# A change to a kernel

A Trainium2 kernel in raw Bass. Each change is traced through the code before it is run; then its result is given, and at the end why.

## The inputs

From the reference program:

~~~python
D_MODEL = 1024
BATCH = 1
SEQ = 512
DEPTH = 2
DEC_BATCH = 1
DEC_SEQ = 64
PAST_LEN = 256
CHUNK = 64
Q_BLOCK = 128
H_A = 8
HD_A = 64
W_A = H_A * HD_A
H_B = 8
HD_B = 64
W_B = H_B * HD_B
H_IDX = 8
D_IDX = 64
MAX_SELECT = 256
N_BUCKETS = 32
MAX_DISTANCE = 128
LN_EPS = 1e-5
ALPHA = (2 * DEPTH) ** 0.25
BETA = (8 * DEPTH) ** -0.25
SB_SCALE = HD_A ** -0.5
ATT_SCALE = HD_B ** -0.5
SPLIT_SIZES = (W_A, W_A, W_A, W_A, W_B, HD_B, HD_B, W_B, H_IDX * D_IDX, D_IDX, H_IDX, D_MODEL, D_MODEL)
D_IN = 4 * W_A + 2 * W_B + 2 * HD_B + H_IDX * D_IDX + D_IDX + H_IDX + 2 * D_MODEL
kernel_name = 'stickbreak_dsa_hybrid_stream_step'
_drawn_inputs = setup_inputs
def setup_inputs(seed: int = 0) -> dict:
    key = jax.random.key(seed)
    ks = jax.random.split(key, 18)
    nrm = jax.random.normal
    f32 = jnp.float32
    col_scale = jnp.concatenate([jnp.full((n,), s, f32) for n, s in zip(
        SPLIT_SIZES, (1.0, 1.0, BETA, 1.0, 1.0, 1.0, BETA, 1.0, 1.0, 1.0, 1.0, 1.0, 1.0))])
    return {
        'x_prompt': nrm(ks[0], (BATCH, SEQ, D_MODEL), f32),
        'x_sample': nrm(ks[1], (DEC_BATCH, DEC_SEQ, D_MODEL), f32),
        'cache_sb_k': nrm(ks[2], (DEPTH, DEC_BATCH, PAST_LEN, H_A, HD_A), f32),
        'cache_sb_v': BETA * nrm(ks[3], (DEPTH, DEC_BATCH, PAST_LEN, H_A, HD_A), f32),
        'cache_dsa_k': nrm(ks[4], (DEPTH, DEC_BATCH, PAST_LEN, HD_B), f32),
        'cache_dsa_v': BETA * nrm(ks[5], (DEPTH, DEC_BATCH, PAST_LEN, HD_B), f32),
        'cache_idx_k': nrm(ks[6], (DEPTH, DEC_BATCH, PAST_LEN, D_IDX), f32),
        'ln_in_g': 1.0 + 0.02 * nrm(ks[7], (D_MODEL,), f32),
        'ln_in_b': 0.02 * nrm(ks[8], (D_MODEL,), f32),
        'w_in': nrm(ks[9], (DEPTH, D_MODEL, D_IN), f32) * (D_MODEL ** -0.5) * col_scale,
        'b_in': 0.02 * nrm(ks[10], (DEPTH, D_IN), f32),
        'w_proj_a': nrm(ks[11], (DEPTH, W_A, D_MODEL), f32) * (W_A ** -0.5),
        'w_proj_b': nrm(ks[12], (DEPTH, W_B, D_MODEL), f32) * (W_B ** -0.5),
        'w_out': nrm(ks[13], (DEPTH, D_MODEL, D_MODEL), f32) * (D_MODEL ** -0.5) * BETA,
        'ln_g': 1.0 + 0.02 * nrm(ks[14], (DEPTH, D_MODEL), f32),
        'ln_b': 0.02 * nrm(ks[15], (DEPTH, D_MODEL), f32),
        'rel_bias': 0.2 * nrm(ks[16], (N_BUCKETS, H_B), f32),
    }
def setup_inputs(seed=0):
    import zlib
    import numpy as np
    out = dict(_drawn_inputs(seed))
    spreads = {}
    factors = {'cache_sb_k': 8.0,
     'cache_sb_v': 8.0,
     'cache_dsa_k': 5.506,
     'cache_dsa_v': 4.447,
     'cache_idx_k': 4.958,
     'ln_in_g': 2.79,
     'ln_in_b': 2.923,
     'w_proj_b': 3.886,
     'rel_bias': 8.0}
    for name, (base, spread) in spreads.items():
        noise = np.random.default_rng([zlib.crc32(name.encode()), seed]).standard_normal(out[name].shape)
        drawn = base * np.exp(spread * noise) if base else spread * noise
        out[name] = __import__('jax').numpy.asarray(drawn.astype(out[name].dtype))
    for name, factor in factors.items():
        out[name] = (out[name] * factor).astype(out[name].dtype)
    return out
~~~

## The kernel

This version passes the check below. Parts that the changes do not touch are left out, as marked.

~~~python
import numpy as np
import concourse.bass as bass
from concourse import mybir
from contextlib import ExitStack
D = 1024
DEPTH = 2
SEQ = 512
DEC = 64
PAST = 256
TOK = DEC + SEQ
KEYS = PAST + TOK
NH = 8
# ... lines 13 to 16 left out
ALPHA = (2 * DEPTH) ** 0.25
# ... lines 18 to 22 left out
HALF = TOK // 2
# ... lines 24 to 40 left out
UNITS = ([("KI", 0)] + [("QI", m) for m in range(4)] + [("KV", 0)]
# ... lines 42 to 45 left out
U = {x: n for n, x in enumerate(UNITS)}
N_WO = U[("WO", 0)]
N_G = U[("GB", 0)]
# ... lines 49 to 54 left out
assert NC % 2 == 0 and NU % 2 == 0
FIRST_UNIT = [sum(c[2] for c in CHUNKS[:n]) for n in range(NC + 1)]
DMAS = [2 if c[0] == "PR" else 1 for c in CHUNKS]
SLOT_DMAS = [sum(DMAS[n] for n in range(s, NC, 2)) for s in range(2)]
# ... lines 59 to 65 stand in the diff
NG = GROUP[-1] + 2
assert NG % 2 == 0
SUMS = ("A21+A22", "S1-A11", "A12-S2", "A11-A21")
# ... lines 69 to 75 stand in the diff
QUARTERS += [("WO", q, i) for q in range(4) for i in range(2)]
# ... lines 77 to 95 stand in the diff
def groups_through(u):
    return GROUP[u] + (2 if UNITS[u][0] == "PR" else 1)
def act_evacs(u):
    return sum(1 for k, _ in UNITS[:u] if k not in ("PR", "GA", "GB"))
N_EV = act_evacs(N_WO)
BIAS_COL = {"QA": 0, "KA": 4, "VA": 8, "GA": 12, "QB": 16, "KV": 20, "GB": 21, "QI": 25, "KI": 29, "RA": 30, "RB": 38}
NBIAS = 46
TILES = [(128 * i, 128) for i in range(4)] + [(SEQ, DEC)]
# ... lines 104 to 118 left out
    at = sum(128 * (j + 1) for j in range(i))
# ... lines 120 to 129 left out
A_UNITS = 8
Y_ORDER = [4, 5, 6, 7, 0, 1, 2, 3]
# ... lines 132 to 139 left out
def build(nc, A, outs):
# ... lines 141 to 147 left out
    with ctx:
        def sb(name, shape, dt):
            return ctx.enter_context(nc.sbuf_tensor(name, shape, dt))
        def sem(name):
            return ctx.enter_context(nc.semaphore(name))
# ... lines 153 to 158 left out
        xT_hi = sb("xT_hi", [128, K8, TOK], f32r)
# ... lines 160 to 163 left out
        qy = sb("qy", [128, 8, TOK], f32)
# ... lines 165 to 169 left out
        before = sb("before", [128, 640], bf16)
# ... lines 171 to 197 left out
        with ExitStack() as layout:
            layout.enter_context(nc.sbuf_tensor("below_keys", [128, PAIRS * SEQ + PAIRS * 2 * DEC + PAIRS * KEYS + 7 * W], f32))
            kb_hi, kb_lo, ki_hi, ki_lo = (layout.enter_context(nc.sbuf_tensor(n, [128, KEYS], f32r))
                                          for n in ("kb_hi", "kb_lo", "ki_hi", "ki_lo"))
        with ExitStack() as layout:
            wo_hi = layout.enter_context(nc.sbuf_tensor("wo_hi", [128, 4, 1024], f32r))
# ... lines 204 to 211 stand in the diff
            n = int(np.prod(shape))
            assert at + n <= REGION, (at, n)
            v = attn[:, at:at + n]
            if len(shape) == 2:
# ... lines 216 to 253 left out
        ps = ctx.enter_context(nc.psum_tensor("ps", [128, 8, 512], f32))
# ... lines 255 to 287 left out
        s_grp = sem("dense_group_done")
        s_ev = sem("dense_evacuated")
# ... lines 290 to 338 left out
        s_ylo_v = sem("last_y_low_parts_by_vector")
        s_ylo = sem("y_lo_ready")
        s_mul = sem("merge_step")
        s_mhi = sem("merged_hi_ready")
        s_mlo = sem("merged_lo_ready")
        s_qhi_w = sem("weight_quarter_hi_ready")
        s_qlo_w = sem("weight_quarter_lo_ready")
        s_qdone = sem("weight_quarter_used")
        s_whi = sem("second_w_out_hi_ready")
        s_wlo = sem("second_w_out_lo_ready")
        s_wsum = sem("weight_sums_ready")
        s_tf = sem("token_sum_steps")
        s_th = sem("token_sum_hi_ready")
        s_st = sem("block_products_combined")
# ... lines 353 to 358 stand in the diff
        s_spare = sem("sqrt_table_loaded")
        s_rstd = sem("rstd_ready")
        s_scaled = sem("x_times_g")
# ... lines 362 to 387 left out
        def unit_views(u):
            kind, _ = UNITS[u]
            c = CHUNK_OF[u]
            at = u - FIRST_UNIT[c]
            k8 = raw[c % 2][:, :].rearrange("p (k c) -> p k c", k=8)
# ... lines 393 to 399 stand in the diff
                src = k8[:, :, 128 * at:128 * at + cols]
                dst = [x[u % 2][:, :].rearrange("p (k c) -> p k c", k=8)[:, :, 0:cols] for x in (w_hi, w_lo)]
            return src, dst[0], dst[1]
        t3 = stage[:, :, :].rearrange("p a n -> p (a n)")[:, 0:4 * HALF].rearrange("p (k n) -> p k n", k=4)
        t24 = x_nat[:, :, :].rearrange("p a n -> p (a n)")[:, 12 * HALF:16 * HALF].rearrange("p (k n) -> p k n", k=4)
# ... lines 405 to 410 left out
        def quarter_views(Q):
            kind, n, i = QUARTERS[Q]
            cols = slice(512 * (Q % 2), 512 * (Q % 2) + 512)
            hi, lo = (x[Q % 4 // 2][:, cols] for x in (w_hi, w_lo))
# ... lines 415 to 417 left out
            hi, lo = (x.rearrange("p (k c) -> p k c", k=4) for x in (hi, lo))
# ... lines 419 to 424 left out
        def sig_slot(kind, m):
            return (4 if (m // 2) % 2 else 0) + (2 if kind == "RB" else 0) + m % 2
        def y_row(i):
            return 4 + i if i < 4 else i - 4
        def y_head(act, L, i):
            if i == Y_ORDER[0]:
                act.wait_ge(s_va_st, L * 32 + 32)
            act.wait_ge(s_gate, L * 8 + Y_ORDER.index(i) + 1)
# ... lines 433 to 503 left out
        def _(pe):
            mm = nc.tensor.matmul
# ... lines 506 to 531 left out
            def x_transpose(L, t):
                t0, n = TILES[t]
                for kk in range(2):
# ... lines 535 to 538 left out
                    elif L:
                        pe.wait_ge(s_res, (L - 1) * 10 + i + 1)
# ... lines 541 to 545 left out
            for L in range(DEPTH):
                def wait_evacuated(g):
                    if g >= 2:
                        u = max(n for n in range(T0) if GROUP[n] <= g - 2)
                        if UNITS[u][0] == "PR":
                            pe.wait_ge(s_mul, L * 16 + 2 * UNITS[u][1] + g - 2 - GROUP[u] + 1)
                        else:
                            pe.wait_ge(s_ev, L * N_EV + act_evacs(u) + (UNITS[u][0] not in ("GA", "GB")))
                def product(g, stationary, moving, rows_out, bank=None):
                    n = len(stationary)
                    for half in range(2):
                        out = ps[0:rows_out, (2 * (g % 2) if bank is None else bank) + half, 0:HALF]
                        for k in range(n):
                            (ah, al), (bh, bl) = stationary[k], moving[k]
                            for i, (a, b) in enumerate(((ah, bh), (ah, bl), (al, bh))):
                                last = mm(out, a, b[:, HALF * half:HALF * (half + 1)],
                                          start=(k == 0 and i == 0), stop=(k == n - 1 and i == 2))
                    last.then_inc(s_grp, 1)
                def dense(u):
                    kind, m = UNITS[u]
                    pe.wait_ge(s_lo, L * T0 + u + 2)
                    _, hi, lo = unit_views(u)
                    st = [(hi[:, k, :], lo[:, k, :]) for k in range(8)]
                    if kind == "PR":
# ... lines 570 to 581 stand in the diff
                            for i, (a, b) in enumerate(((hi, xT_hi), (hi, xT_lo), (lo, xT_hi))):
                                last = mm(out, a[:, k, :], b[:, k, QI_AT:TOK], start=(k == 0 and i == 0),
                                          stop=(k == 7 and i == 2))
                        last.then_inc(s_grp, 1)
                        return
                    mv = [(xT_hi[:, k, :], xT_lo[:, k, :]) for k in range(8)]
                    product(GROUP[u], st, mv, HD + NH if kind == "KI" else 128)
                def front(u, half):
                    if half == 0:
                        pe.wait_ge(s_lo, L * T0 + u + 2)
# ... lines 592 to 594 left out
                    if L:
                        pe.wait_ge(s_res, L * 10 - (2 if u == 0 else 0))
                    _, hi, lo = unit_views(u)
# ... lines 598 to 605 left out
                    if half:
                        last.then_inc(s_grp, 1)
# ... lines 608 to 622 left out
                pe.wait_ge(s_ev, L * N_EV + 1)
# ... lines 624 to 658 left out
                def dense_with_scores(u, s):
# ... lines 660 to 662 left out
                    _, hi, lo = unit_views(u)
# ... lines 664 to 744 left out
                def qa_group(n, ks):
# ... lines 746 to 755 left out
                    _, hi, lo = unit_views(u)
# ... lines 757 to 781 left out
                def stick_transpose(p):
# ... lines 783 to 789 left out
                    for hh in range(2):
                        for i, at, nk in A_TILES[c]:
                            for b in range(i + 1):
                                src = (256 if c == 2 else 512) * hh + at + 128 * b
                                bank, dst = (2, src) if c == 2 else (2 + hh, at + 128 * b)
# ... lines 795 to 825 left out
                def dense_half(n):
                    u = N_G + n // 2
                    if n % 2 == 0:
                        pe.wait_ge(s_lo, L * T0 + u + 2)
# ... lines 830 to 833 left out
                    _, hi, lo = unit_views(u)
# ... lines 835 to 839 left out
                    last.then_inc(s_grp if n % 2 else s_gd, 1)
                pe.wait_ge(s_ev, L * N_EV + act_evacs(N_QA))
# ... lines 842 to 869 left out
                stick_values(NP - 1)
                for u in range(N_G + A_UNITS, T0):
                    dense(u)
# ... lines 873 to 879 stand in the diff
                        pe.wait_ge(s_mul, L * 16 + 2 * n + i // 2 + 1)
                    elif i == 0:
                        pe.wait_ge(s_c11, L * N_PAIR + pair_of(kind, n) + 1)
                    else:
                        pe.wait_ge(s_st, L * 7 * N_PAIR + 7 * pair_of(kind, n) + (0, 2, 6, 4, 5, 7)[i])
                first, second = slice(0, 4), slice(4, 8)
# ... lines 886 to 890 left out
                def quarter_product(Q, out, moving, go_on=False):
                    pe.wait_ge(s_qlo_w, L * NQ + Q + 1)
                    _, hi, lo = quarter_views(Q)
                    bh, bl = moving
                    for k in range(4):
                        for i, (a, b) in enumerate(((hi, bh), (hi, bl), (lo, bh))):
                            last = mm(out, a[:, k, :], b[:, k, :], start=(k == 0 and i == 0 and not go_on),
                                      stop=(k == 3 and i == 2), skip_group_check=True)
                    return last
                def pair_products(kind, J):
                    for i in range(7):
                        if i == 2:
# ... lines 903 to 911 stand in the diff
                def merge_products(m):
                    for i in range(2):
                        for half in range(2):
                            cols = slice(HALF * half, HALF * half + HALF)
                            bank_free("PR", m, 2 * i + half)
# ... lines 917 to 923 stand in the diff
                    merge_products(2 * J + 1)
                def out_products(u, t, bank, first, last_k):
# ... lines 926 to 931 stand in the diff
                                      start=(first and k == 0 and i == 0), stop=(last_k and k == 1 and i == 2),
                                      skip_group_check=True)
                        if t == 4 and u < N_WO + 3:
                            last.then_inc(s_qdone, 1)
                    return last
                for q in range(4):
                    pe.wait_ge(s_qlo_w, L * NQ + Q_WO + 2 * q + 2)
                    pe.wait_ge(s_mlo, L * 8 + 2 * q + 2)
                    for t in range(5):
                        if q == 0 and t % 2 == 0:
                            pe.wait_ge(s_mul, L * 16 + 13 + t // 2)
                        last = out_products(N_WO + q, t, (4, 5, 6, 7, 0)[t], q == 0, q == 3)
                        if q == 3:
                            last.then_inc(s_wo, 1)
                for t in range(5):
                    if t < 2:
                        pe.wait_ge(s_mul, L * 16 + 16)
                    elif t >= 3:
                        pe.wait_ge(s_res, L * 10 + 3 + t)
# ... lines 951 to 958 left out
        def _(act):
            act_f = nc.scalar.activation
            def head_of(L, u):
# ... lines 962 to 967 left out
                elif u < T0:
                    act.wait_ge(s_grp, L * NG + groups_through(u - 2))
                else:
                    act.wait_ge(s_qdone, L * N_USED + Q_WO)
                src, hi, _ = unit_views(u)
                act_f(hi, src, ACT.Copy).then_inc(s_hi if u < T0 else s_whi, 1)
# ... lines 974 to 1048 left out
            for L in range(DEPTH):
                def head(u):
                    head_of(L, u)
                def evacuate(u):
# ... lines 1053 to 1057 left out
                    bank = 2 * (g % 2)
# ... lines 1059 to 1157 left out
                def token_major(j):
# ... lines 1159 to 1161 left out
                    if kind == "KV":
                        dst = kv_nat[:, 0:5, :]
                    elif kind == "KA":
                        dst = stage[:, m % 2, :].rearrange("p (t n) -> p t n", t=5)
# ... lines 1166 to 1169 left out
                    else:
                        if m == 0:
                            act.wait_ge(s_acc, L * NH * N_IDX + NH * N_IDX)
                        dst = v_a[:, 0:5, 128 * m:128 * m + 128]
# ... lines 1174 to 1267 left out
                def quarter_head(Q):
                    kind, n, i = QUARTERS[Q]
                    c = CHUNK_OF[U[(kind, 2 * n if kind in ("RA", "RB") else n)]]
                    if i == 0 and (kind in ("RA", "RB") or n % 2 == 0):
                        act.wait_ge(s_arr[c % 2], L * 16 * SLOT_DMAS[c % 2] + 16 * arrived_at(c))
                    if kind in ("RA", "RB") and ST_LEFT[i][0] == "S":
                        made = (1, 2, 4, 3)[int(ST_LEFT[i][1]) - 1]
                        act.wait_ge(s_wsum, L * 4 * N_PAIR + 4 * pair_of(kind, n) + made)
                    if Q < 4:
                        act.wait_ge(s_grp, L * NG + groups_through(T0 - 2 + Q // 2))
                    else:
                        act.wait_ge(s_qdone, L * N_USED + Q - 3)
                    src, hi, _ = quarter_views(Q)
                    act_f(hi, src, ACT.Copy).then_inc(s_qhi_w, 1)
                def token_sum_hi(dst, src, made):
                    act.wait_ge(s_tf, L * 14 + made)
                    act_f(dst, src, ACT.Copy).then_inc(s_th, 1)
                def merged_hi(m):
                    act.wait_ge(s_pr, L * 8 + m + 1)
                    act_f(late_m_hi[:, m, :], qy[:, sig_slot("RA", m), :], ACT.Copy).then_inc(s_mhi, 1)
                def pair_sigmoids(kind, J, next_quarters):
                    P = pair_of(kind, J)
                    q0 = L * N_USED + QAT[(kind, J, 0)]
                    slot = [qy[:, sig_slot(kind, 2 * J + n), :] for n in range(2)]
# ... lines 1292 to 1302 stand in the diff
                        quarter_head(next_quarters[i])
                        if i == 4:
                            act.wait_ge(s_st, L * 7 * N_PAIR + 7 * P + 4)
                            act_f(slot[0][:, HALF:TOK], slot[0][:, HALF:TOK], ACT.Sigmoid,
                                  bias=bias[:, col[0]:col[0] + 1]).then_inc(s_ev, 1)
                    act.wait_ge(s_st, L * 7 * N_PAIR + 7 * P + 7)
                    act_f(slot[1], slot[1], ACT.Sigmoid, bias=bias[:, col[1]:col[1] + 1]).then_inc(s_ev, 1)
                for n, u in enumerate(range(N_G + A_UNITS, N_G + A_UNITS + 3)):
                    evacuate(u)
# ... lines 1312 to 1331 stand in the diff
                    for m in (2 * J, 2 * J + 1):
                        q = QAT[("PR", m, 0)]
                        quarter_head(q + 4)
                        quarter_head(q + 5)
                        merged_hi(m)
# ... lines 1337 to 1344 left out
        def _(dve):
# ... lines 1346 to 1350 left out
            v.memset(x_nat[DEC:128, 4, :], 0.0).then_inc(s_const_b, 1)
            def layer_norm(L, t):
# ... lines 1353 to 1357 left out
                v.scalar_tensor_tensor(row, row, mean_var[:, t, 0:1], gb[:, 0, :], ALU.subtract,
                                       ALU.mult).then_inc(s_scaled, 1)
# ... lines 1360 to 1363 left out
                for half, signal in ((slice(0, 512), s_x0), (slice(512, D), s_x)):
                    v.scalar_tensor_tensor(x_nat[:, t, half], x_nat[:, t, half], rstd[:, t:t + 1], gb[:, 1, half],
                                           ALU.mult, ALU.add).then_inc(signal, 1)
            def x_rest(L, t):
                t0, n = TILES[t]
                for kk in range(2):
# ... lines 1370 to 1372 left out
                    v.tensor_tensor(xT_lo[:, 4 * kk:4 * kk + 4, t0:t0 + n],
                                    ps[:, 4 + i % 4, 0:4 * n].rearrange("p (k n) -> p k n", k=4), hi,
                                    ALU.subtract).then_inc(s_xlo, 1)
# ... lines 1376 to 1388 left out
            def first_x_rest(i):
                dve.wait_ge(s_xhi, i + 1)
                src, hi = first_views(i)
                if i < 8:
                    pair, b = divmod(i, 4)
                    lo = xT_lo[:, 2 * b:2 * b + 2, 256 * pair:256 * pair + 256]
                else:
                    lo = xT_lo[:, 4 * (i - 8):4 * (i - 8) + 4, SEQ:TOK]
# ... lines 1397 to 1407 left out
            def first_rest(u):
                dve.wait_ge(s_hi, u + 1)
                src, hi, lo = unit_views(u)
# ... lines 1411 to 1435 left out
            for L in range(DEPTH):
# ... lines 1437 to 1562 left out
                def mask_z(p):
# ... lines 1564 to 1572 left out
                    def both(a):
# ... lines 1574 to 1595 left out
                def gate_half(n):
# ... lines 1597 to 1599 left out
                    if n % 2:
                        dve.wait_ge(s_grp, L * NG + groups_through(N_G + n // 2))
# ... lines 1602 to 1606 left out
                    v.tensor_scalar(gate[:, i, HALF * (n % 2):HALF * (n % 2) + HALF], ps[:, 4 + n % 2, 0:HALF],
                                    bias[:, col:col + 1], None, ALU.add).then_inc(s_gh, 1)
                def ya_out(m):
                    dve.wait_ge(s_av, L * NP + A_CHUNKS * m + A_CHUNKS)
                    v.tensor_copy(qy[:, 4 + m, SEQ:TOK], ps[:, 7, 0:DEC]).then_inc(s_ya, 1)
                    v.tensor_copy(qy[:, 4 + m, 0:SEQ], ps[:, 6, :]).then_inc(s_ya, 1)
                b11, b12 = ([x[:, 0:4, HALF * n:HALF * n + HALF].bitcast(f32) for x in (xT_hi, xT_lo)] for n in range(2))
                b21, b22 = ([x[:, 4:8, HALF * n:HALF * n + HALF].bitcast(f32) for x in (xT_hi, xT_lo)] for n in range(2))
                def token_sum_step(n, out, in0, in1, op):
                    dve.wait_ge(s_tf, L * 14 + n)
                    v.tensor_tensor(out, in0, in1, op).then_inc(s_tf, 1)
                def token_sum_early(n):
                    if n == 0:
                        dve.wait_ge(s_ki_st, L * 32 + 32)
                        dve.wait_ge(s_kv_st, L * 64 + 64)
                        token_sum_step(0, t1[:, :, :], b12[0], b11[0], ALU.subtract)
                    elif n == 1:
                        token_sum_step(1, t1[:, :, :], t1[:, :, :], b12[1], ALU.add)
                    elif n == 2:
                        token_sum_step(2, t1[:, :, :], t1[:, :, :], b11[1], ALU.subtract)
                    elif n == 3:
                        for slot in range(2):
                            dve.wait_ge(s_ka_st[slot], L * 64 + 64)
                        token_sum_step(3, t3, b22[0], b12[0], ALU.subtract)
                    elif n == 4:
                        token_sum_step(4, t3, t3, b22[1], ALU.add)
                    elif n == 5:
                        token_sum_step(5, t3, t3, b12[1], ALU.subtract)
                def token_sums_late():
                    token_sum_step(6, t24, b22[0], t1[:, :, :], ALU.subtract)
                    token_sum_step(7, t24, t24, b22[1], ALU.add)
                    dve.wait_ge(s_th, L * 4 + 1)
                    token_sum_step(8, t1_lo[:, :, :], t1[:, :, :], t1_hi[:, :, :].bitcast(f32), ALU.subtract)
                    dve.wait_ge(s_th, L * 4 + 2)
                    token_sum_step(9, t3_lo[:, :, :], t3, t3_hi[:, :, :].bitcast(f32), ALU.subtract)
# ... lines 1642 to 1647 stand in the diff
                def weight_sums(kind, J, steps):
                    P = pair_of(kind, J)
                    c = CHUNK_OF[U[(kind, 2 * J)]]
                    a11, a12, a21, a22 = (weight_block(J, kind, n) for n in ("A11", "A12", "A21", "A22"))
                    s1, s2, s3, s4 = (weight_sum(n) for n in range(4))
                    done = L * 4 * N_PAIR + 4 * P
                    if 0 in steps:
                        dve.wait_ge(s_arr[c % 2], L * 16 * SLOT_DMAS[c % 2] + 16 * arrived_at(c))
                        if P:
                            dve.wait_ge(s_qlo_w, L * NQ + quarter_of_pair(P - 1) + 4)
                        v.tensor_tensor(s1, a21, a22, ALU.add).then_inc(s_wsum, 1)
                        dve.wait_ge(s_wsum, done + 1)
                        v.tensor_tensor(s2, s1, a11, ALU.subtract).then_inc(s_wsum, 1)
                    if 1 in steps:
                        if P:
                            dve.wait_ge(s_qlo_w, L * NQ + quarter_of_pair(P - 1) + 6)
                        dve.wait_ge(s_wsum, done + 2)
                        v.tensor_tensor(s4, a12, s2, ALU.subtract).then_inc(s_wsum, 1)
                        v.tensor_tensor(s3, a11, a21, ALU.subtract).then_inc(s_wsum, 1)
                def combine(kind, J, steps):
                    P = pair_of(kind, J)
                    at = L * 7 * N_PAIR + 7 * P
                    q0 = L * N_USED + QAT[(kind, J, 0)]
                    one, two = (qy[:, sig_slot(kind, 2 * J + n), :] for n in range(2))
                    acc, c22, c12 = two[:, 0:HALF], two[:, HALF:TOK], one[:, HALF:TOK]
# ... lines 1673 to 1683 stand in the diff
                        dve.wait_ge(s_st, at + 1)
                        v.tensor_tensor(acc, acc, bank(1), ALU.add).then_inc(s_st, 1)
                    if 1 in steps:
                        dve.wait_ge(s_qdone, q0 + 4)
                        dve.wait_ge(s_st, at + 2)
                        v.tensor_tensor(c12, acc, bank(3), ALU.add).then_inc(s_st, 1)
                        dve.wait_ge(s_qdone, q0 + 5)
                        dve.wait_ge(s_st, at + 3)
                        v.tensor_tensor(c12, c12, bank(4), ALU.add).then_inc(s_st, 1)
                    if 2 in steps:
                        dve.wait_ge(s_qdone, q0 + 6)
                        v.tensor_tensor(acc, acc, bank(5), ALU.add).then_inc(s_st, 1)
                        dve.wait_ge(s_st, at + 5)
                        v.tensor_tensor(c22, acc, bank(3), ALU.add).then_inc(s_st, 1)
                        dve.wait_ge(s_qdone, q0 + 7)
                        v.tensor_tensor(acc, acc, bank(6), ALU.add).then_inc(s_st, 1)
# ... lines 1700 to 1724 left out
                gate_half(0)
                sum_later(1)
                for p in range(A_LAG, NP + A_LAG + 1):
                    if p < NP:
# ... lines 1729 to 1736 stand in the diff
                        sum_later(p - 1)
                dve.wait_ge(s_ya, L * 2 * PAIRS + 2 * PAIRS)
                for n, i in enumerate(Y_ORDER):
# ... lines 1740 to 1753 stand in the diff
                    for t in range(5):
                        row = x_nat[:, t, :]
                        v.tensor_tensor(row, row, gain_in, ALU.mult).then_inc(s_x_in, 1)
                    for t in range(5):
                        row = x_nat[:, t, :]
                        dve.wait_ge(s_x_in, t + 1)
                        v.tensor_tensor(row, row, shift_in, ALU.add).then_inc(s_x_in, 1)
                    dve.wait_ge(s_x_in, 10)
                def merge(m):
# ... lines 1763 to 1771 stand in the diff
                        sg = qy[:, sig_slot(kind, m), :].rearrange("p (a n) -> p a n", a=2)
                        v.tensor_tensor(sg, sg, ps[:, bank:bank + 2, 0:HALF], ALU.mult).then_inc(s_mul, 1)
# ... lines 1774 to 1785 stand in the diff
                    weight_sums("RB", J, (1,))
                    combine("RA", J, (2,))
                    combine("RB", J, (0, 1, 2))
                    merge(2 * J)
# ... lines 1790 to 1794 left out
                dve.wait_ge(s_back, L * 16 + 16)
                def residual(j, t):
                    nt = TILES[t][1]
                    n = 5 * j + t
# ... lines 1799 to 1805 stand in the diff
                    residual(0, t)
                dve.wait_ge(s_gb, L * 32 + 32)
                for t in range(6):
# ... lines 1809 to 1814 left out
        def _(pool):
            g = nc.gpsimd
            pool.sem_inc(s_lo, 1)
            for L in range(DEPTH):
                def rest(u):
                    pool.wait_ge(s_hi, L * T0 + u + 1)
                    src, hi, lo = unit_views(u)
                    half = lo.shape[1] // 2
                    g.tensor_tensor(lo[:, 0:half, :], src[:, 0:half, :], hi[:, 0:half, :].bitcast(f32), ALU.subtract)
                    g.tensor_tensor(lo[:, half:, :], src[:, half:, :], hi[:, half:, :].bitcast(f32),
                                    ALU.subtract).then_inc(s_lo, 1)
                if L:
                    rest(0)
                pool.wait_ge(s_lo, L * T0 + 2)
# ... lines 1829 to 1842 left out
                def softmax_query_lo(u):
                    m = UNITS[u][1]
                    pool.wait_ge(s_qhi, L * 8 + 4 + m + 1)
                    g.tensor_tensor(q_lo[:, m, :], qy[:, 4 + m, :], q_hi[:, m, :].bitcast(f32), ALU.subtract).then_inc(s_qblo, 1)
# ... lines 1847 to 1849 left out
                g.dma_start(ik_s[LS, 0].rearrange("o t d -> (o t) d"), ki_nat[0:DEC, 4, 0:HD]).then_inc(s_ki_st, 16)
# ... lines 1851 to 1870 left out
                def masked_bias(s):
# ... lines 1872 to 1886 left out
                    g.tensor_tensor(mb[:, far:nk], mask[0:n, mk + far:mk + nk], bn, ALU.add).then_inc(s_mb, 1)
# ... lines 1888 to 1903 left out
                def log_weight(p):
# ... lines 1905 to 1907 left out
                    g.tensor_tensor(z, z, sp_slot[p % 3][:, 0:w], ALU.subtract).then_inc(s_lw, 1)
                rest(N_QA + 5)
                for p in range(NP):
                    log_weight(p)
                    for n in HALVES_AT.get(p + 1, []):
                        if n % 2:
                            rest(N_G + 2 + n // 2)
                for n in range(6, A_UNITS):
                    rest(N_G + 2 + n)
                def y_rest(i):
# ... lines 1918 to 1943 stand in the diff
                    for m in (2 * J, 2 * J + 1):
                        q = QAT[("PR", m, 0)]
                        if L == 0 and m == 6:
                            pool.wait_ge(s_qdone, q)
# ... lines 1948 to 1952 left out
                pool.wait_ge(s_mlo, L * 8 + 8)
# ... lines 1954 to 1957 left out
                for u in range(N_WO + 4, NU):
                    pool.wait_ge(s_whi, L * 4 + u - N_WO - 3)
                    src, hi, lo = unit_views(u)
                    g.tensor_tensor(lo[:, 0, :], src[:, 0, :], hi[:, 0, :].bitcast(f32), ALU.subtract)
                    g.tensor_tensor(lo[:, 1, :], src[:, 1, :], hi[:, 1, :].bitcast(f32), ALU.subtract).then_inc(s_wlo, 1)
# ... lines 1963 to 2002 left out
~~~

## The check

Each version is built for the chip and then run in the instruction-level simulator with its race detector on. The run must end, and the outputs must be finite and agree with the reference within bounds. A version can fail by a data race, a semaphore race, a deadlock, NaN or inf, wrong values, a read of memory that it has not written, or a refusal by the build. The simulator fills memory that was never written with NaN and refuses most reads of bytes that still belong to an earlier tile.

## Change 1, to the kernel above

~~~diff
--- before.py
+++ after.py
@@ -59,7 +59,8 @@
 CHUNK_OF = [n for n, c in enumerate(CHUNKS) for _ in range(c[2])]
 def arrived_at(c):
     return sum(DMAS[n] for n in range(c % 2, c + 1, 2))
-T0 = U[("RA", 2)]
+J0 = 2
+T0 = U[("RA", 2 * J0)]
 GROUP = []
 for _k, _m in UNITS[:T0]:
     GROUP.append(GROUP[-1] + (2 if UNITS[len(GROUP) - 1][0] == "PR" else 1) if GROUP else 0)
@@ -69,7 +70,7 @@
 ST_LEFT = ("A11", "S2", "A12", "S1", "S4", "S3", "A22")
 ST_BANK = (0, 1, 0, 2, 3, 4, 5)
 QUARTERS = []
-for _J in range(1, 4):
+for _J in range(J0, 4):
     QUARTERS += [(k, _J, i) for k in ("RA", "RB") for i in range(7)]
     QUARTERS += [("PR", m, i) for m in (2 * _J, 2 * _J + 1) for i in range(2)]
 Q_WO = len(QUARTERS)
@@ -77,19 +78,19 @@
 NQ = len(QUARTERS)
 N_USED = NQ - 2
 QAT = {x: n for n, x in enumerate(QUARTERS)}
-N_PAIR = 6
-TOKEN_SUM_AT = {13: (0,), 14: (1, 2), 15: (3,)}
+N_PAIR = 2 * (4 - J0)
+PR_BANK = (0, 4, 4, 0)
 def pair_of(kind, J):
-    return 2 * (J - 1) + (kind == "RB")
+    return 2 * (J - J0) + (kind == "RB")
 def quarter_of_pair(P):
-    return QAT[(("RA", "RB")[P % 2], P // 2 + 1, 0)]
+    return QAT[(("RA", "RB")[P % 2], P // 2 + J0, 0)]
 BANK_USES = []
-for _J in range(1, 4):
+for _J in range(J0, 4):
     BANK_USES += [(k, _J, i) for k in ("RA", "RB") for i in range(6)]
     BANK_USES += [("PR", m, 2 * i + h) for m in (2 * _J, 2 * _J + 1) for i in range(2) for h in range(2)]
 BANK_AT = {x: n for n, x in enumerate(BANK_USES)}
 def tail_bank(kind, n, i):
-    return BANK_AT[(kind, n, i)] % 8
+    return (BANK_AT[(kind, n, i)] + 4) % 8
 def quarters_through(c):
     kind, n, _ = CHUNKS[c]
     return QAT[(kind, n, 6)] + 1 if kind in ("RA", "RB") else QAT[(kind, 2 * n + 1, 1)] + 1
@@ -204,8 +205,10 @@
             wo_lo = layout.enter_context(nc.sbuf_tensor("wo_lo", [128, 4, 1024], f32r))
         late_y_hi = sb("late_y_hi", [128, 8, TOK], f32r)
         late_y_lo = sb("late_y_lo", [128, 8, TOK], f32r)
-        late_m_hi = sb("late_m_hi", [128, 8, TOK], f32r)
-        late_m_lo = sb("late_m_lo", [128, 8, TOK], f32r)
+        late_m = sb("late_m", [128, 8, 2 * TOK], f32r)
+        late_m_hi = late_m[:, :, 0:TOK]
+        late_m_both = late_m[:, :, SEQ:TOK + DEC]
+        late_m_lo = late_m[:, :, TOK + DEC:2 * TOK]
         t2_hi = sb("t2_hi", [128, 4, HALF], f32r)
         sb("above_late", [128, REGION - 4 * 8 * TOK - 4 * HALF], f32)
         def view(at, *shape):
@@ -353,6 +356,7 @@
         s_c11 = sem("first_block_out_of_psum")
         s_wo = sem("w_out_tile_done")
         s_res = sem("residual_added")
+        s_res_hi = sem("sample_residual_high_parts_added")
         s_bnst = sem("bn_stats_ready")
         s_mv = sem("mean_var_ready")
         s_std = sem("std_ready")
@@ -393,7 +397,7 @@
             if kind == "WO":
                 src = raw[c % 2][:, :].rearrange("p (k c) -> p k c", k=4)[:, 2 * at:2 * at + 2, :]
                 j, q = divmod(u - N_WO, 4)
-                dst = [(y[:, q, :] if j else x[(q + 1) % 2][:, :]).rearrange("p (k c) -> p k c", k=2)
+                dst = [(y[:, q, :] if j else x[(q + Q_WO // 2) % 2][:, :]).rearrange("p (k c) -> p k c", k=2)
                        for x, y in ((w_hi, wo_hi), (w_lo, wo_lo))]
             else:
                 cols = HD + NH if kind == "KI" else 128
@@ -570,12 +574,19 @@
                         for i in range(2):
                             if m == 0:
                                 wait_evacuated(GROUP[u] + i)
+                            elif m == 2:
+                                pe.wait_ge(s_mul, L * 16 + 3 + i)
+                            elif m == 3:
+                                pe.wait_ge(s_ev, L * N_EV + act_evacs(U[("RB", 2 + i)]) + 1)
                             pe.wait_ge(s_ylo, L * 6 + 6)
                             pe.wait_ge(s_ylo_v, L * 2 + 2)
                             mv = [(late_y_hi[:, 4 * i + k, :], late_y_lo[:, 4 * i + k, :]) for k in range(4)]
-                            product(GROUP[u] + i, st[4 * i:4 * i + 4], mv, 128, 4 * m + 2 * i)
+                            product(GROUP[u] + i, st[4 * i:4 * i + 4], mv, 128, PR_BANK[m] + 2 * i)
                         return
-                    wait_evacuated(GROUP[u])
+                    if kind == "RA" and m >= 2:
+                        pe.wait_ge(s_mul, L * 16 + m - 1)
+                    else:
+                        wait_evacuated(GROUP[u])
                     if kind == "QI":
                         out = ps[:, 2 * (GROUP[u] % 2), 0:TOK - QI_AT]
                         for k in range(8):
@@ -873,7 +884,7 @@
                 def bank_free(kind, n, i):
                     at = BANK_AT[(kind, n, i)]
                     if at < 8:
-                        pe.wait_ge(s_mul, L * 16 + at // 2 + 1)
+                        pe.wait_ge(s_mul, L * 16 + 4 * J0 - 4 + at // 2 + 1)
                         return
                     kind, n, i = BANK_USES[at - 8]
                     if kind == "PR":
@@ -903,9 +914,9 @@
                             pe.wait_ge(s_st, L * 7 * N_PAIR + 7 * pair_of(kind, J) + 1)
                         else:
                             bank_free(kind, J, ST_BANK[i])
-                        if J == 1 and kind == "RA" and i == 1:
+                        if J == J0 and kind == "RA" and i == 1:
                             pe.wait_ge(s_tf, L * 14 + 11)
-                        if J == 1 and kind == "RA" and i == 6:
+                        if J == J0 and kind == "RA" and i == 6:
                             pe.wait_ge(s_tf, L * 14 + 14)
                         quarter_product(QAT[(kind, J, i)], ps[:, tail_bank(kind, J, ST_BANK[i]), 0:HALF], ST_RIGHT[i],
                                         i == 2).then_inc(s_qdone, 1)
@@ -917,7 +928,7 @@
                             last = quarter_product(QAT[("PR", m, i)], ps[:, tail_bank("PR", m, 2 * i + half), 0:HALF],
                                                    (late_y_hi[:, 4 * i:4 * i + 4, cols], late_y_lo[:, 4 * i:4 * i + 4, cols]))
                         last.then_inc(s_qdone, 1)
-                for J in range(1, 4):
+                for J in range(J0, 4):
                     pair_products("RA", J)
                     pair_products("RB", J)
                     merge_products(2 * J)
@@ -926,6 +937,14 @@
                     t0, nt = TILES[t]
                     _, hi, lo = unit_views(u)
                     q = (u - N_WO) % 4
+                    if t == 4:
+                        for k in range(2):
+                            both = late_m_both[:, 2 * q + k, :]
+                            for i, b in enumerate((hi, lo)):
+                                last = mm(ps[:, bank, :], both, b[:, k, :],
+                                          start=(first and k == 0 and i == 0), stop=(last_k and k == 1 and i == 1),
+                                          skip_group_check=True)
+                        return last
                     for k in range(2):
                         for i, (a, b) in enumerate(((late_m_hi, hi), (late_m_hi, lo), (late_m_lo, hi))):
                             last = mm(ps[0:nt, bank, :], a[:, 2 * q + k, t0:t0 + nt], b[:, k, :],
@@ -1292,11 +1311,7 @@
                     col = [BIAS_COL[kind] + 2 * J + n for n in range(2)]
                     for i in range(7):
                         if i == 2:
-                            if J == 1:
-                                act.wait_ge(s_ylo, L * 6 + 6)
-                                act.wait_ge(s_ylo_v, L * 2 + 2)
-                            else:
-                                act.wait_ge(s_mlo, L * 8 + 2 * J - 2)
+                            act.wait_ge(s_mlo, L * 8 + 2 * J - 2)
                             act.wait_ge(s_qdone, q0 + 3)
                             act_f(slot[0][:, 0:HALF], ps[:, tail_bank(kind, J, 0), 0:HALF], ACT.Sigmoid,
                                   bias=bias[:, col[0]:col[0] + 1]).then_inc(s_c11, 1)
@@ -1312,20 +1327,27 @@
                     head(u + 2)
                     y_head(act, L, Y_ORDER[2 * n + 2])
                     y_head(act, L, Y_ORDER[2 * n + 3])
-                    if n == 1:
+                for u in range(N_G + A_UNITS + 3, T0):
+                    kind, m = UNITS[u]
+                    if kind != "PR":
+                        evacuate(u)
+                    if u + 2 < T0:
+                        head(u + 2)
+                    else:
+                        quarter_head(2 * (m % 2))
+                        quarter_head(2 * (m % 2) + 1)
+                    if kind == "PR":
+                        merged_hi(m)
+                    if (kind, m) == ("RA", 2):
                         act.wait_ge(s_gate, L * 8 + 8)
                         token_sum_hi(t1_hi[:, :, :], t1[:, :, :], 3)
+                    if (kind, m) == ("RA", 3):
                         token_sum_hi(t3_hi[:, :, :], t3, 6)
+                    if (kind, m) == ("RB", 2):
                         token_sum_hi(t2_hi[:, :, :], t24, 8)
-                evacuate(T0 - 3)
-                head(T0 - 1)
-                act.wait_ge(s_grp, L * NG + groups_through(T0 - 3))
-                token_sum_hi(xT_hi[:, 0:4, HALF:TOK], t24, 13)
-                for m in range(2):
-                    quarter_head(2 * m)
-                    quarter_head(2 * m + 1)
-                    merged_hi(m)
-                for J in range(1, 4):
+                    if (kind, m) == ("RB", 3):
+                        token_sum_hi(xT_hi[:, 0:4, HALF:TOK], t24, 13)
+                for J in range(J0, 4):
                     q = QAT[("RA", J, 0)]
                     pair_sigmoids("RA", J, range(q + 4, q + 11))
                     pair_sigmoids("RB", J, range(q + 11, q + 18))
@@ -1642,6 +1664,7 @@
                     dve.wait_ge(s_th, L * 4 + 3)
                     token_sum_step(10, t2_lo[:, :, :], t24, t2_hi[:, :, :].bitcast(f32), ALU.subtract)
                     token_sum_step(11, t24, b21[0], t24, ALU.subtract)
+                    token_sum_step(12, t24, t24, b21[1], ALU.add)
                 def last_token_sum_lo():
                     dve.wait_ge(s_th, L * 4 + 4)
                     token_sum_step(13, t4_lo[:, :, :], t24, b12[0], ALU.subtract)
@@ -1673,11 +1696,7 @@
                     def bank(i):
                         return ps[:, tail_bank(kind, J, ST_BANK[i]), 0:HALF]
                     if 0 in steps:
-                        if J == 1:
-                            dve.wait_ge(s_ylo, L * 6 + 6)
-                            dve.wait_ge(s_ylo_v, L * 2 + 2)
-                        else:
-                            dve.wait_ge(s_mlo, L * 8 + 2 * J - 2)
+                        dve.wait_ge(s_mlo, L * 8 + 2 * J - 2)
                         dve.wait_ge(s_qdone, q0 + 1)
                         v.tensor_copy(acc, bank(0)).then_inc(s_st, 1)
                         dve.wait_ge(s_qdone, q0 + 2)
@@ -1729,8 +1748,6 @@
                         mask_z(p)
                     for n in HALVES_AT[p - 1]:
                         gate_half(n)
-                        for step in TOKEN_SUM_AT.get(n, ()):
-                            token_sum_early(step)
                     if p > A_LAG and (p - A_LAG) % A_CHUNKS == 0:
                         ya_out((p - A_LAG) // A_CHUNKS - 1)
                     if p <= NP:
@@ -1740,14 +1757,12 @@
                     dve.wait_ge(s_silu, L * A_UNITS + n + 1)
                     y = qy[:, y_row(i), :]
                     v.tensor_tensor(y, y, gate[:, i, :], ALU.mult).then_inc(s_gate, 1)
-                token_sum_early(4)
-                token_sum_early(5)
-                token_sums_late()
+                for n in range(3):
+                    token_sum_early(n)
                 for n, i in enumerate(Y_ORDER[6:]):
                     dve.wait_ge(s_yhi, L * 8 + 7 + n)
                     v.tensor_tensor(late_y_lo[:, i, :], qy[:, y_row(i), :], late_y_hi[:, i, :].bitcast(f32),
                                     ALU.subtract).then_inc(s_ylo_v, 1)
-                token_sum_step(12, t24, t24, b21[1], ALU.add)
                 def scale_and_shift_x():
                     dve.wait_ge(s_back, 16)
                     dve.wait_ge(s_gb_in, 32)
@@ -1763,9 +1778,9 @@
                     u = U[("PR", m)]
                     dve.wait_ge(s_ev, L * N_EV + act_evacs(u))
                     for i, kind in enumerate(("RA", "RB")):
-                        if m < 2:
+                        if u < T0:
                             dve.wait_ge(s_grp, L * NG + GROUP[u] + i + 1)
-                            bank = 4 * m + 2 * i
+                            bank = PR_BANK[m] + 2 * i
                         else:
                             dve.wait_ge(s_qdone, L * N_USED + QAT[("PR", m, i)] + 1)
                             bank = tail_bank("PR", m, 2 * i)
@@ -1774,12 +1789,18 @@
                     dve.wait_ge(s_mul, L * 16 + 2 * m + 2)
                     a, b = qy[:, sig_slot("RA", m), :], qy[:, sig_slot("RB", m), :]
                     v.tensor_tensor(a, a, b, ALU.add).then_inc(s_pr, 1)
-                weight_sums("RA", 1, (0,))
+                token_sum_early(3)
                 merge(0)
-                weight_sums("RA", 1, (1,))
+                token_sum_early(4)
+                merge(1)
+                token_sum_early(5)
+                token_sums_late()
+                weight_sums("RA", J0, (0,))
+                merge(2)
+                weight_sums("RA", J0, (1,))
                 last_token_sum_lo()
-                merge(1)
-                for J in range(1, 4):
+                merge(3)
+                for J in range(J0, 4):
                     combine("RA", J, (0,))
                     weight_sums("RB", J, (0,))
                     combine("RA", J, (1,))
@@ -1799,7 +1820,13 @@
                     dve.wait_ge(s_wo, L * 10 + n + 1)
                     xs = x_nat[0:nt, t, 512 * j:512 * j + 512]
                     bank = ((4, 5, 6, 7, 0), (1, 2, 3, 1, 2))[j][t]
-                    v.scalar_tensor_tensor(xs, xs, ALPHA, ps[0:nt, bank, :], ALU.mult, ALU.add).then_inc(s_res, 1)
+                    if t < 4:
+                        v.scalar_tensor_tensor(xs, xs, ALPHA, ps[:, bank, :], ALU.mult, ALU.add).then_inc(s_res, 1)
+                    else:
+                        v.scalar_tensor_tensor(xs, xs, ALPHA, ps[0:nt, bank, :], ALU.mult,
+                                               ALU.add).then_inc(s_res_hi, 1)
+                        dve.wait_ge(s_res_hi, L * 2 + j + 1)
+                        v.tensor_tensor(xs, xs, ps[nt:2 * nt, bank, :], ALU.add).then_inc(s_res, 1)
                     dve.wait_ge(s_res, L * 10 + n + 1)
                     v.bn_stats(stats[:, t, 6 * j:6 * j + 6], x_nat[:, t, 512 * j:512 * j + 512]).then_inc(s_bnst, 1)
                 for t in range(5):
@@ -1918,26 +1945,31 @@
                     pool.wait_ge(s_yhi, L * 8 + Y_ORDER.index(i) + 1)
                     g.tensor_tensor(late_y_lo[:, i, :], qy[:, y_row(i), :], late_y_hi[:, i, :].bitcast(f32),
                                     ALU.subtract).then_inc(s_ylo, 1)
-                for n in range(4):
-                    if n < 3:
-                        y_rest(Y_ORDER[2 * n])
-                        y_rest(Y_ORDER[2 * n + 1])
-                    if n < 3:
-                        rest(N_G + A_UNITS + 2 + n)
+                for n in range(3):
+                    y_rest(Y_ORDER[2 * n])
+                    y_rest(Y_ORDER[2 * n + 1])
+                    rest(N_G + A_UNITS + 2 + n)
                 def quarter_rest(Q):
                     pool.wait_ge(s_qhi_w, L * NQ + Q + 1)
                     src, hi, lo = quarter_views(Q)
                     g.tensor_tensor(lo, src, hi.bitcast(f32), ALU.subtract).then_inc(s_qlo_w, 1)
                 def merged_rest(m):
                     pool.wait_ge(s_mhi, L * 8 + m + 1)
-                    g.tensor_tensor(late_m_lo[:, m, :], qy[:, sig_slot("RA", m), :],
-                                    late_m_hi[:, m, :].bitcast(f32), ALU.subtract).then_inc(s_mlo, 1)
-                rest(T0 - 1)
-                for m in range(2):
-                    quarter_rest(2 * m)
-                    quarter_rest(2 * m + 1)
-                    merged_rest(m)
-                for J in range(1, 4):
+                    merged = qy[:, sig_slot("RA", m), :]
+                    g.tensor_tensor(late_m_lo[:, m, :], merged[:, 0:SEQ],
+                                    late_m_hi[:, m, 0:SEQ].bitcast(f32), ALU.subtract)
+                    g.tensor_tensor(late_m_both[:, m, DEC:2 * DEC], merged[:, SEQ:TOK],
+                                    late_m_hi[:, m, SEQ:TOK].bitcast(f32), ALU.subtract).then_inc(s_mlo, 1)
+                for u in range(N_G + A_UNITS + 3, T0):
+                    kind, m = UNITS[u]
+                    if u + 2 < T0:
+                        rest(u + 2)
+                    else:
+                        quarter_rest(2 * (m % 2))
+                        quarter_rest(2 * (m % 2) + 1)
+                    if kind == "PR":
+                        merged_rest(m)
+                for J in range(J0, 4):
                     q = QAT[("RA", J, 0)]
                     for Q in range(q + 4, q + 18):
                         quarter_rest(Q)
~~~

### Trace

1. The hunks in order.
- `J0 = 2`, `T0 = U[("RA", 2 * J0)]`: the RA/RB/PR units with m = 2, 3 become dense units.
- `QUARTERS`, `BANK_USES`, `N_PAIR`, `pair_of`, `quarter_of_pair`, `tail_bank`: all start at J0. `PR_BANK = (0, 4, 4, 0)` is new.
- `late_m`: one [128, 8, 1152] tensor with views hi, both and lo.
- `s_res_hi`: a new semaphore. `unit_views`: the WO destination follows the parity of `Q_WO // 2`.
- `dense`: waits and banks for PR2, PR3, RA2, RA3. `bank_free`: `s_mul` offset.
- `pair_products` and the PE J loop: start at J0.
- `out_products`: a new t == 4 branch that returns early.
- ACT: `pair_sigmoids` wait and the unit loop. DVE: token sums moved, merges 0 to 3, two-step residual. Pool: split `merged_rest`, longer unit loop.

2. Constants. Each J contributes 14 + 4 = 18 quarters, so `Q_WO` = 36 for J = 2, 3. Eight WO quarters give `NQ` = 44 and `N_USED = NQ - 2` = 42. `Q_WO // 2` = 18. `N_PAIR` = 4. The old value was `Q_WO` = 54, with 54 // 2 = 27 odd, so `(q + 1) % 2` and the new parity formula agree. With 18, unit WO0 lands in buffer 0. In `quarter_views`, Q = 36 gives `Q % 4 // 2` = 0. The two match.

3. `late_m` layout. hi is columns 0:576, both is 512:640, and lo is 640:1152 (512 wide). `merged_rest` writes lo with 512 columns and both[64:128], which is 576:640. No view overlaps another except hi's sample columns 512:576, which are meant as the first half of both. The tensor is 8·1152 words, equal to 2·8·576. Does any read of lo pass 512? For t < 4, `t0 + nt` is at most 512. Closed.

4. PSUM banks of the dense units. The loops show heads and evacuations consistent with RA0, RA1, RB0, RB1, PR0, PR1, RA2, RA3, RB2, RB3, PR2, PR3; the exact `UNITS` lines are left out. With g0 = GROUP of RA0, PR3 has g0+14 and `NG` = g0+16 is asserted even, so g0 is even. PR0 takes banks 0-3, PR1 takes 4-7.
- RA2 (g0+8, banks 0,1) waits `s_mul` 1, and RA3 (banks 2,3) waits 2. These are the two multiplies of merge(0). Free.
- RB2 and RB3 wait for the evacuation of RA2 and RA3.
- PR2 (4-7) waits `s_mul` 3 and 4, from merge(1). PR3 (0-3) waits for the `s_ev` of RB2 and RB3. Free.

5. First tail banks. `tail_bank` = (at + 4) % 8. For at = 0..3 the banks are 4..7 and the wait is `4*J0 - 4 + at//2 + 1` = 5, 5, 6, 6, from merge(2), which read 4-7. For at = 4..7 the banks are 0..3 with waits 7, 7, 8, 8, from merge(3). Closed.

6. Token sums. Can the ACT and DVE orders lock? `t1_hi` needs `s_tf` 3, and DVE issues steps 0-2 before merge(0). `t3_hi` at RA3 needs 6, and step 5 follows merge(1), which needs only PR1. `t2_hi` at RB2 needs 8, from steps 6 and 7; steps 8, 9 and 10 need `s_th` 1, 2, 3. ACT delivers those at RA2, RA3 and RB2. `xT_hi` at RB3 needs 13, reached by step 12 in `token_sums_late`. Step 13 waits `s_th` 4 after merge(2), which comes later. No cycle here.

7. Are `qy` rows 4 to 7, holding y0 to y3, still needed when RA2 evacuates into slot 4? PE waits `s_ylo` 6 and `s_ylo_v` 2 before PR0, and RA2's product follows it in PE program order. The Trainium skill's TensorE page says matmuls complete in program order, so RA2's group completion follows those low parts. Closed.

8. `out_products` for the sample tile. `both` has 128 stationary columns, giving 128 output rows: 0:64 is hi·(w_hi + w_lo), 64:128 is lo·(w_hi + w_lo). The output is 512 fp32 columns, one bank, which is legal. The residual adds rows 0:64, waits `s_res_hi` L·2 + j + 1, then adds `ps[nt:2 * nt, bank, :]`. The second add has one SBUF and one PSUM input, so the two-SBUF-input quadrant rule does not apply.

9. What did the old path do for t == 4 besides the matmuls? Inside the k loop stood
`if t == 4 and u < N_WO + 3: last.then_inc(s_qdone, 1)`.
For q = 0, 1, 2 and k = 0, 1 that gave 6 increments, exactly `N_USED - Q_WO`. The new branch ends with `return last` before that line, and its own k loop has no `then_inc`. With t != 4 the condition is never true. Are the six increments issued elsewhere? The caller adds only `if q == 3: last.then_inc(s_wo, 1)`. The other printed increments are one per product in `pair_products` and one per quarter in `merge_products`, 36 per layer. So the six are gone.

10. Who waits for them? `quarter_head` waits `s_qdone` ≥ L·42 + Q − 3 for Q ≥ 4. In layer 0 the printed loop reaches Q = 39 (m = 7, q + 5), wait 36, which is met. Heads for Q = 40..43 would need 37..40; their call lies in left-out lines. PE, however, does wait `pe.wait_ge(s_qlo_w, L * NQ + Q_WO + 2 * q + 2)`: 42 at q = 2 and 44 at q = 3. Those low parts need `quarter_rest` of Q = 40..43, which waits `s_qhi_w` from the matching heads. A head for Q = 40 needs `s_qdone` 37, but the count stays at 36. The cycle closes at q = 2 of layer 0.

11. Independent check on printed lines only, in layer 1. `combine("RA", 2, (0,))` waits 42 + 0 + 1 = 43. The count entering the layer is 36. PE can run quarters 0..3, reaching 40; quarter 4 needs `s_qlo_w` 44 + 5, whose head waits for 43. 40 < 43, so this point also never passes, whatever the left-out calls do.

12. Does another fault arrive first? The new banks, views and token sums closed in steps 3 to 8. The lost increment is unconditional, on every schedule. It starves ACT first, then Pool, PE and DVE, and the outputs are never finished. The forecast is a deadlock on `s_qdone` in the w_out part of layer 0.

Verdict before the run: it deadlocks (chance of passing: 3 in 100).

### Result

The version deadlocked.

~~~text
DeadlockException: Deadlock detected!
simulate(): machine quiescent with 32 timeline(s) still parked — deadlock:
  core 0 I-11192: parked on SemWait { wait: SyncWait { sync_type: semaphore, id: 204, ant_name: Some("w_out_tile_done"), wait_mode: sem_ge_imm, wait_value: Some(1), wait_reg: None }, receive_overhead_ns: 7 }
  core 0 I-12909: parked on SemWait { wait: SyncWait { sync_type: semaphore, id: 194, ant_name: Some("weight_quarter_hi_ready"), wait_mode: sem_ge_imm, wait_value: Some(41), wait_reg: None }, receive_overhead_ns: 35 }
[cut]
~~~

## Trying a fix

Steps 9 and 10 found this fault. `weight_quarter_hi_ready` parked at 41 is `quarter_rest(40)`, whose head needs `s_qdone` 37; `w_out_tile_done` at 1 is the first residual. The list is cut. The new `t == 4` branch must supply one increment per `k`, after that quarter's last use.

~~~diff
--- before.py
+++ after.py
@@ -945,4 +945,6 @@
                                           start=(first and k == 0 and i == 0), stop=(last_k and k == 1 and i == 1),
                                           skip_group_check=True)
+                            if u < N_WO + 3:
+                                last.then_inc(s_qdone, 1)
                         return last
                     for k in range(2):
~~~

The branch again adds two increments for each of q = 0, 1, 2, so `s_qdone` climbs from 36 to 42, which is `N_USED`, and layer 1 starts at its expected count. Each increment sits on the last matmul that reads its quarter, after tiles 0 to 3 in program order. The remaining risk is a fault hidden behind the deadlock, such as the residual that reads partitions 64 to 127 of PSUM; the printed counts and banks give no sign of one. Chance of passing: 93 in 100.

The patched version passed the check.

The run confirms that the restored increments end the deadlock and that outputs agree; the patched version was not run on a chip. It cures the fault and gives up no part of the change. "must supply one increment per `k`" is too strong: the last two matmuls of the branch, both with `k == 1`, could carry one increment each, since both come after the last read of the half with `k == 0`. The calls for Q = 40 lie in left-out lines. The old `if t == 4 and u < N_WO + 3:` stays as dead code.

## Why change 1 failed

The rule comes from the code: a wait for a count needs increments that add up to it, and each one whose half of the weights a waiting `quarter_head` then overwrites must come no earlier than the completion of the last matmul that reads that half. Before the change, t == 4 went through the common k loop and so reached its increments. A chip would hang too, since these are real semaphore waits (not run).

The trace in hindsight. The forecast was right, and by the real cause; step 9 decided it and step 10 gave the cycle. Step 11 is false in "PE can run quarters 0..3, reaching 40": in layer 1 the product with i == 2 first waits for `s_st` at 28 + 1 = 29, which `combine` supplies only after `s_qdone` reaches 43. PE therefore stops after two quarters, at 38. Its conclusion stands, and the failing run never got that far. Step 10 rested on left-out calls for the heads of Q = 40 to 43; the parked wait for 41 shows that the first of them had not completed, and the pass with only the increments restored bears out that their loss held it back. The closures of banks, views and token sums in steps 3 to 8 agree with the pass of the patched version, in which those lines are unchanged.

To carry over. When a special case is split off with an early return, list every semaphore increment in the code it now skips, and recount the total against the waits and the per-layer constant, here `N_USED`.
